# A change to a kernel

A Trainium2 kernel in raw Bass. Each change is traced through the code before it is run; then its result is given, and at the end why.

## The inputs

From the reference program:

~~~python
D_MODEL = 1024
BATCH = 1
SEQ = 256
DEPTH = 2
GRID_W = 64
CTX_LEN = 256
EPS = 1e-6
F32 = jnp.float32
MLA_HEADS = 4
MLA_Q_RANK = 256
MLA_KV_RANK = 128
MLA_NOPE = 64
MLA_ROPE = 32
MLA_V = 64
MLA_QK = MLA_NOPE + MLA_ROPE
Q_BLOCK = 128
ROPE_BASE = 10000.0
HG_HEADS = 4
HG_DK = 64
HG_DV = 64
ML_HEADS = 4
ML_DK = 64
ML_DV = 64
RT_HEADS = 4
RT_DK = 64
RT_DV = 64
CHUNK = 64
N_BRANCH = 4
BRANCH_W = 256
D_FF = 4 * D_MODEL
IN_SIZES = (
    MLA_Q_RANK, MLA_KV_RANK, MLA_ROPE,
    HG_HEADS * HG_DK, HG_HEADS * HG_DV, HG_HEADS * HG_DK, HG_HEADS * HG_DK, HG_HEADS * HG_DV,
    ML_HEADS * ML_DK, ML_HEADS * ML_DK, ML_HEADS * ML_DV, ML_HEADS * ML_DV, 4 * ML_HEADS,
    RT_HEADS * RT_DK, RT_HEADS * RT_DK, RT_HEADS * RT_DV, RT_HEADS * RT_DV,
    N_BRANCH * D_MODEL,
)
IN_WIDTH = sum(IN_SIZES)
kernel_name = 'hybrid_mla_hgrn2_mlstm_retention_dit'
~~~

The reference program's inputs, by name, type and shape:

~~~text
x: float32 [1, 256, 1024]
c: float32 [1, 1024]
ctx: float32 [1, 256, 1024]
c_ctx: float32 [1024]
w_mod: float32 [2, 1024, 6144]
b_mod: float32 [2, 6144]
norm1_g: float32 [2, 1024]
norm2_g: float32 [2, 1024]
w_in: float32 [2, 1024, 7856]
mla_qa_g: float32 [2, 256]
mla_kva_g: float32 [2, 128]
w_uq: float32 [2, 256, 384]
w_ukv: float32 [2, 128, 512]
mla_qn_g: float32 [2, 96]
mla_kn_g: float32 [2, 96]
hg_lb_raw: float32 [2, 256]
hg_norm_g: float32 [2, 64]
ml_gate_b: float32 [2, 16]
ml_norm_g: float32 [2, 64]
rt_decay_logit: float32 [2, 2, 4]
rt_norm_g: float32 [2, 64]
w_branch: float32 [2, 4, 256, 1024]
w_out: float32 [2, 1024, 1024]
w_ff1: float32 [2, 1024, 4096]
w_ff2: float32 [2, 4096, 1024]
~~~

## The kernel

This version passes the check below. Parts that the changes do not touch are left out, as marked.

~~~python
from contextlib import ExitStack
import concourse.bass as bass
from concourse import mybir
ALU = mybir.AluOpType
ACT = mybir.ActivationFunctionType
F32 = mybir.dt.float32
F32R = mybir.dt.float32r
BF16 = mybir.dt.bfloat16
U16 = mybir.dt.uint16
AX_X = mybir.AxisListType.X
P = 128
D = 1024
KD = D // P
# ... lines 14 to 26 left out
IN_COLS = {
    "ql": (0, 256), "kv": (256, 416),
    "hq": (416, 672), "hv": (672, 928), "hff": (928, 1184), "hfb": (1184, 1440), "hg": (1440, 1696),
# ... lines 30 to 43 left out
    def up(self, event):
        self.count += 1
        self.events[event] = self.count
        return self.sem, 1
    def at(self, event):
        return self.sem, self.reached.get(event, 1)
# ... lines 50 to 60 left out
def pack_of(key):
    _, l, b = key
# ... lines 63 to 67 left out
FIRST = 4
FIRST_TILES = [(name, j) for name in ("hff", "hfb") for j in range(2)]
# ... lines 70 to 73 left out
PARTED = [("in", n) for n in ("hff", "hfb", "hv", "hg", "mq", "mk", "mv", "mo", "rq", "rk", "rv", "rg")]
# ... lines 75 to 95 left out
def ff_product(l, f, j=1):
    kind, _, b, *half = ff_block(l, f)
# ... lines 98 to 100 left out
def weight_plan():
    plan = []
    for l in range(DEPTH):
        for n in ("hff", "hfb", "hq", "hv", "hg", "mq", "mk", "mv", "mo", "mg", "rq", "rk", "rv", "rg"):
# ... lines 105 to 124 left out
for _n, _w in (("ident", 128), ("ones", 128), ("upto", 128), ("from", 128), ("rotm", 128),
               ("rotr", 128), ("eps", 1), ("sel", 32), ("sel16", 16)):
# ... lines 127 to 130 left out
TB["pair"] = (1920, 1920 + 7 * 128)
NTB = 2816
NTR = 4 * 512 + 512
def build(nc, io, reached):
    with ExitStack() as ctx:
        def sb(name, cols, dt=F32):
            return ctx.enter_context(nc.sbuf_tensor(name, [P, cols], dt))
        signals = {}
        def signal(name):
            signals[name] = Signal(ctx.enter_context(nc.semaphore(name)), reached.get(name, {}))
            return signals[name]
        whi = [sb(f"whi{i}", KD * 256, F32R)[:, :] for i in range(2)]
        tf = sb("tf", NTF)
        tb = sb("tb", NTB, BF16)
        pair_mask = tb[:, TB["pair"][0]:TB["pair"][1]].bitcast(U16)
        par = sb("par", 2 * NPAR)
        SQ = sb("SQ", 2 * T)[:, :].rearrange("p (a t) -> p a t", a=2)
        RS = sb("RS", 2 * T)[:, :].rearrange("p (a t) -> p a t", a=2)
# ... lines 149 to 154 stand in the diff
        lden = sb("lden", 16)
        cs = sb("cs", KD * 2)
        wide = sb("wide", KD * 46)[:, :].rearrange("p (k c) -> p k c", k=KD)
        mrow = sb("mrow", 256)[:, :]
        modt = sb("modt", 2 * 96)
        coef = sb("coef", 2 * 32)
        lbt = sb("lbt", 16)
        small = sb("small", 256)
        sm = sb("sm", 64)
        with ExitStack() as shared:
            H, OUT, ACC, arena, X, ring = [shared.enter_context(nc.sbuf_tensor(name, [P, units * T], F32))
                                  for name, units in (("H", KD), ("OUT", 4), ("ACC", KD), ("arena", 45), ("X", KD),
                                                      ("ring", SLOTS * SLOT // T))]
        parts = ctx.enter_context(nc.sbuf_tensor("parts", [P, (3 * KD + 4 + 45 + SLOTS * SLOT // T) * T], F32R))
        X = X[:, :].rearrange("p (k t) -> p k t", k=KD)
        H = H[:, :].rearrange("p (k t) -> p k t", k=KD)
        ACC = ACC[:, :].rearrange("p (k t) -> p k t", k=KD)
        OUT = OUT[:, :].rearrange("p (n j t) -> p n j t", n=2, j=2)
# ... lines 173 to 175 left out
        def tab(name, rows=P):
            a, b = TF[name]
            return tf[0:rows, a:b]
# ... lines 179 to 185 left out
        modv = modt[:, :].rearrange("p (l m s) -> p l m s", l=2, m=48)
# ... lines 187 to 204 left out
        M_HI, M_LO = [part(i, KD).rearrange("p (k t) -> p k t", k=KD) for i in (0, 65)]
# ... lines 206 to 253 left out
        QL_SQ = [SQ[:, 1, :], RS[:, 0, :]]
# ... lines 255 to 267 left out
        s_first = [signal(f"first_modulation_loaded{i}") for i in range(2 * FIRST)]
# ... lines 269 to 273 left out
        s_sq = signal("squares")
        s_sum = signal("squares_summed")
        s_nrm = signal("normed")
# ... lines 277 to 339 left out
        for n, key in enumerate(plan):
            slot_count[n % SLOTS] += 16 * len(sources(key))
            ready.append(slot_count[n % SLOTS])
        def weights(pe, key, cols=None):
# ... lines 344 to 348 left out
        def read(eng, name):
            eng.wait_ge(*product.at(name))
            return bank_of(name)
        def freed(name, sig, event):
            new_frees[name] = (sig, event)
# ... lines 354 to 359 left out
        def _(pe):
            turn = [0]
            holder = {}
            def bank(name, fixed=None):
                b = ROTATING + fixed if fixed is not None else turn[0] % ROTATING
                turn[0] += fixed is None
                before = holder.get(b)
                if before is not None and frees:
                    sig, event = frees[before]
                    pe.wait_ge(*signals[sig].at(event))
                holder[b] = name
                new_banks[name] = b
                return PS[b]
            def dense(name, w, cols, rhs, kt, n, m=P):
                ps = bank(name)
# ... lines 375 to 378 left out
            def split(l, part):
                kind, c = part[0], 256
                if kind == "in":
                    a, b = IN_COLS[part[1]]
                    c = b - a
                return [w[:, 0:KD * c].rearrange("p (k c) -> p k c", k=KD) for w in (high_of(part), low_of(l, part))]
            def parted(key, l, part, j, x_hi, x_lo, n, first=None, m=P):
                w_hi, w_lo = split(l, part)
                ps = bank(key)
                c = slice(j * P, j * P + m)
                for k in range(KD):
# ... lines 390 to 393 left out
                    pe.matmul(ps[0:m, 0:n], w_hi[:, k, c], x_hi[:, k, 0:n], start=(k == 0), stop=False)
                    pe.matmul(ps[0:m, 0:n], w_hi[:, k, c], x_lo[:, k, 0:n], start=False, stop=False)
                    last = pe.matmul(ps[0:m, 0:n], w_lo[:, k, c], x_hi[:, k, 0:n], start=False, stop=(k == KD - 1))
                last.then_inc(*product.up(key))
            def value_step(l, name, j, k, ps):
                w_hi, w_lo = split(l, ("in", name))
                t = slice(j * P, (j + 1) * P)
                if j == 0 and k % 4 == 0:
                    pe.wait_ge(*s_ml.at(("w", l, ("in", name), k // 4)))
                pe.matmul(ps[:, 0:256], M_HI[:, k, t], w_hi[:, k, :], start=(k == 0), stop=False)
                pe.matmul(ps[:, 0:256], M_HI[:, k, t], w_lo[:, k, :], start=False, stop=False)
                last = pe.matmul(ps[:, 0:256], M_LO[:, k, t], w_hi[:, k, :], start=False, stop=(k == KD - 1))
                if k == KD - 1:
                    last.then_inc(*product.up((name, l, j)))
            def proj(l, name, j):
# ... lines 409 to 411 left out
                if name in VALUES:
                    ps = bank(key)
                    for k in range(KD):
                        value_step(l, name, j, k, ps)
                else:
                    parted(key, l, ("in", name), j, M_HI, M_LO,
                           nt if name in ("hq", "hg", "mq", "mo", "rq", "rg", "ql") else T,
                           m=32 if (name, j) == ("kv", 1) else P)
            def gate_products(l):
                new_last[("in", l, "mg")] = ("mgp", l)
                pe.wait_ge(*s_ml.at(("mg", l)))
                ps = bank(("mgp", l))
                for k in range(KD):
                    for x in (M_HI, M_LO):
                        last = pe.matmul(ps[0:32, :], MG_W[:, k, :], x[:, k, :], start=(k == 0 and x is M_HI),
                                         stop=(k == KD - 1 and x is M_LO))
                last.then_inc(*product.up(("mgp", l)))
            def gate_columns(l):
                pe.wait_ge(*s_pa.at(("mgc", l)))
                ps = bank(("mg", l, 0))
                for i in range(4):
                    last = pe.matmul(ps[:, i * 16:(i + 1) * 16], SG[0:32, 0, i * P:(i + 1) * P], tab("sel16", 32),
# ... lines 434 to 441 left out
            def modulation(key):
# ... lines 443 to 445 left out
                ps = bank(("mrow", pack), fixed=1) if i == 0 else PS[ROTATING + 1]
                modulate_rows(ps, w, i, i == 0, key == pack_end(pack)).then_inc(*product.up(key))
                new_last[key] = key
            def modulation_columns(pack):
                n = pack[2]
                pe.wait_ge(*s_row.at(("row", pack)))
                ps = bank(("mcol", pack))
                for j in range(2):
                    last = pe.matmul(ps[:, j * 2 * n:(j + 1) * 2 * n], mrow[:, j * P:(j + 1) * P], tab("sel")[:, 0:2 * n],
                                     start=True, stop=True)
                last.then_inc(*product.up(("mcol", pack)))
            def first_rows(i):
                if i == 0:
                    pe.wait_ge(*s_sil.at("wide"))
                ps = bank(("mrow", i), fixed=-2 + i % 2)
                for x in range(2):
                    pe.wait_ge(s_first[2 * i + x].sem, 16)
                    last = modulate_rows(ps, first_block(2 * i + x), x, x == 0, x == 1)
                last.then_inc(*product.up(("mrow", i)))
            def first_columns(i):
                pe.wait_ge(*s_row.at(("row", i)))
                ps = bank(("mcol", i), fixed=1)
                for j in range(2):
                    a = 256 * (i % 2) + j * P
# ... lines 470 to 511 stand in the diff
                last.then_inc(*product.up(key))
            def merge(l, n, ms=range(KD)):
                nt = T if l == 0 else LAT
                last_round = 1 if l == 0 else 0
                for m in ms:
                    j, i = divmod(m, 2)
                    slot = weights(pe, ("gate", l, n, j))
                    wb = slot[:, 2048:2560].rearrange("p (k c) -> p k c", k=2)
                    parted(("gt", l, n, m), l, ("gate", n, j), i, M_HI, M_LO, nt)
# ... lines 521 to 528 left out
            def branch_turn(n, l, g):
                pe.wait_ge(*s_ov.at(("on", n, l, g)))
                ps = bank(("ot", n, l, g))
                for j in range(2):
                    for i in range(2):
                        last = pe.transpose(ps[:, (2 * j + i) * P:(2 * j + i + 1) * P],
                                            RS[:, g, (2 * i + j) * P:(2 * i + j + 1) * P], tab("ident"))
                last.then_inc(*product.up(("ot", n, l, g)))
            def hgrn_level(l, L):
# ... lines 538 to 545 left out
                for c in range(nch):
                    if L and c % 2 == 0:
                        pe.wait_ge(*s_hm.at(("mask", l, L, c // 2)))
                    ps = bank(("hl", l, L, c))
                    w = 64 if 0 < L <= 32 else P
                    for h in range(HEADS):
                        for x in range(0, P, w):
                            t = slice(c * P + x, c * P + x + w)
# ... lines 554 to 556 left out
            def hgrn_cross(l):
                nseg = 2 if l == 0 else 1
                pe.wait_ge(*s_hd.at(("dec", l, 128)))
                for j in range(2):
                    for d in range(2):
                        ps = bank(("h128", l, j, d))
                        r = slice(64 * d, 64 * d + 64)
# ... lines 564 to 573 left out
                for h in range(HEADS):
                    ps = bank(("h256", l, h))
# ... lines 576 to 579 left out
            def hgrn_values(l):
# ... lines 581 to 584 left out
                for g in range(rounds):
                    ps = bank(("o", HG, l, g), fixed=g)
                    for i in range(2):
                        for h in range(HEADS):
                            for step in range(done, done + steps):
                                j, k = divmod(step, KD)
                                if k == 0:
                                    pv = bank(("rv", l, j))
# ... lines 593 to 610 left out
            def mlstm_rows(l):
                pe.wait_ge(*s_lv.at(("before", l, 1, 3)))
                ps = bank(("lF", l))
                out = ps[:, 0:32].rearrange("p (s d h) -> p s d h", s=4, d=2)
                pe.matmul(ps[:, 0:32], tab("ones"), lbefore.rearrange("p s d h -> p (s d h)"), start=True, stop=False)
                pe.matmul(out[:, :, 0, :], tab("upto"), logf[:, :, 0, :], start=False, stop=False)
                last = pe.matmul(out[:, :, 1, :], tab("from"), logf[:, :, 1, :], start=False, stop=True)
                last.then_inc(*product.up(("lF", l)))
            def mlstm_turn(l):
                for r, src in enumerate((GP, FP)):
                    pe.wait_ge(*s_lv.at(("cols", l, r)))
                    ps = bank(("lT", l, r))
                    for s in range(4):
                        last = pe.transpose(ps[0:64, s * P:(s + 1) * P], src[:, s, :], tab("ident"))
                    last.then_inc(*product.up(("lT", l, r)))
            def scores3(key, l, k, q, h):
                r = 64 * (h % 2)
                for b in range(3 if l == 0 else 2):
                    ps = bank((key, l, h, b))
# ... lines 630 to 635 left out
            def mlstm(l):
                nt = T if l == 0 else LAT
                pe.wait_ge(*s_lv.at(("rows", l)))
                ps = bank(("lm", l))
                for s in range(nt // P):
                    last = pe.transpose(ps[:, s * 64:(s + 1) * 64], RS[0:64, 1, s * P:(s + 1) * P],
                                        tab("ident", 64)[:, 0:64])
                last.then_inc(*product.up(("lm", l)))
                for h in range(HEADS):
                    for d in range(2):
                        ps = bank(("lM", l, h, d))
                        one = tab("ident")[32 * d:32 * d + 4, 32 * d + h:32 * d + h + 1].broadcast_to([4, P])
                        pe.matmul(ps[:, 0:nt], one, RS[32 * d:32 * d + 4, 0, 0:nt],
# ... lines 649 to 654 left out
            def mlstm_values(l, h):
                for d in range(2):
                    ps = bank(("lo", l, h, d))
# ... lines 658 to 669 left out
            def retention_turn(l):
                pe.wait_ge(*s_pv.at(("rk", l, 1)))
                for x, src in enumerate((RQ, RK)):
                    ps = bank(("rr", l, x))
                    pe.matmul(ps[:, :].rearrange("p (j t) -> p j t", j=2), tab("rotr"), src[:, :, 0:LAT],
                              start=True, stop=True).then_inc(*product.up(("rr", l, x)))
            def retention(l):
                merge(l, ML, ML_FILL[0])
                pe.wait_ge(*s_rv.at(("rot", l, 1)))
                outs = [bank(("o", RT, l, g), fixed=g) for g in range(2 if l == 0 else 1)]
# ... lines 680 to 695 left out
            def mla_heads(l):
# ... lines 697 to 699 left out
                ps = bank(("kvs", l))
                for s in range(4):
                    last = pe.matmul(ps[:, s:s + 1], SQ[:, 0, s * P:(s + 1) * P], tab("ones")[:, 0:1],
# ... lines 703 to 705 left out
                ps = bank(("qls", l))
                for s in range(nq):
                    for j in range(2):
                        last = pe.matmul(ps[:, s:s + 1], QL_SQ[j][:, s * P:(s + 1) * P], tab("ones")[:, 0:1],
# ... lines 710 to 713 left out
                spread(("kvb", l), aroot[:, 0:4], 4)
                spread(("qlb", l), aroot[:, 4:8], nq)
# ... lines 716 to 720 left out
                for h in range(HEADS):
                    ps = bank(("ak", l, h))
                    pe.matmul(ps[0:64, :], w[:, h, 0, :], AKV, start=True, stop=True)\
                        .then_inc(*product.up(("ak", l, h)))
                for s in range(4):
                    ps = bank(("av", l, s))
# ... lines 727 to 745 left out
            def mla_scores(l, h, g):
                if h + g == 0:
                    pe.wait_ge(*s_av.at(("rope", l, 1, 1)))
                for i in range(2):
                    q0 = g * LAT + i * P
                    k0 = 0 if g == 0 else LAT
                    ps = bank(("as", l, h, g, i))
                    pe.matmul(ps[:, 0:T - k0], AQ[0:QK, h, q0:q0 + P], AK[0:QK, h, k0:T], start=True, stop=True)\
                        .then_inc(*product.up(("as", l, h, g, i)))
            def mla_values(l, h, g, n):
                s0 = 0 if g == 0 else 2
                for i in range(2):
                    pe.wait_ge(*s_aa.at(("exp", l, h, g, i)))
                    ps = bank(("at", l, h, g, i))
                    for s in range(s0, 4):
                        last = pe.transpose(ps[:, s * P:(s + 1) * P], AP_[2 * (n % 2) + i][:, (s - s0) * P:(s - s0 + 1) * P],
                                            tab("ident"))
                    last.then_inc(*product.up(("at", l, h, g, i)))
            def mla_output(l, h, g, n):
                s0 = 0 if g == 0 else 2
                pe.wait_ge(*s_aa.at(("pt", l, h, g, 1)))
                ps = bank(("o", MLA, l, g), fixed=g) if h == 0 else PS[ROTATING + g]
# ... lines 768 to 770 left out
            def ff_multiply(l, f):
                nt = T if l == 0 else LAT
                kind, _, b, *half = ff_block(l, f)
                kt, width = (KD, 256) if kind == "ff1" else (16, P)
                w_hi, w_lo = [w.rearrange("p (k c) -> p k c", k=kt) for w in ff_parts(l, f)]
                x_hi, x_lo = (H_HI, H_LO) if kind == "ff1" else (HID_HI, HID_LO)
                for j in range(width // P):
                    key = ff_product(l, f, j)
                    ps = bank(key)
                    c = slice(j * P, (j + 1) * P)
                    for k in range(kt):
# ... lines 782 to 785 left out
                        pe.matmul(ps[:, 0:nt], w_hi[:, k, c], x_hi[:, k, 0:nt], start=(k == 0), stop=False)
                        pe.matmul(ps[:, 0:nt], w_hi[:, k, c], x_lo[:, k, 0:nt], start=False, stop=False)
                        last = pe.matmul(ps[:, 0:nt], w_lo[:, k, c], x_hi[:, k, 0:nt], start=False, stop=(k == kt - 1))
                    last.then_inc(*product.up(key))
            def ff_first(l):
                nt = T if l == 0 else LAT
                tiles = [(f, j, bank(ff_product(l, f, j))) for f in range(2) for j in range(2)]
                for k in range(KD):
                    pe.wait_ge(*s_h.at(("h", l, 1, k)))
                    for f, j, ps in tiles:
                        w_hi, w_lo = [w.rearrange("p (k c) -> p k c", k=KD)[:, k, j * P:(j + 1) * P] for w in ff_parts(l, f)]
                        if j == 0 and k % 4 == 0:
                            pe.wait_ge(*s_wlo.at((l, f, k // 4)))
                        pe.matmul(ps[:, 0:nt], w_hi, H_HI[:, k, 0:nt], start=(k == 0), stop=False)
                        pe.matmul(ps[:, 0:nt], w_lo, H_HI[:, k, 0:nt], start=False, stop=False)
                    pe.wait_ge(*s_hl.at(("hl", l, k)))
                    for f, j, ps in tiles:
                        w_hi = ff_parts(l, f)[0].rearrange("p (k c) -> p k c", k=KD)[:, k, j * P:(j + 1) * P]
                        last = pe.matmul(ps[:, 0:nt], w_hi, H_LO[:, k, 0:nt], start=False, stop=(k == KD - 1))
# ... lines 805 to 807 left out
            for l in range(DEPTH):
                nt = T if l == 0 else LAT
                rounds = range(2 if l == 0 else 1)
                if l == 0:
                    first_rows(0)
                norm_sum(l, 0)
                first_products(l)
                def fill(tiles):
                    for name, j in tiles:
# ... lines 817 to 888 left out
        def _(sp):
# ... lines 890 to 904 left out
            def load_first(i):
                for x in range(2):
                    a = (i + FIRST * x) * 2048
# ... lines 908 to 916 left out
            for n in range(3, len(plan)):
# ... lines 918 to 923 left out
                if plan[n] == ("in", 1, "hq"):
                    for i, ks in enumerate((slice(0, 6), slice(6, KD))):
# ... lines 926 to 941 left out
        def _(act):
            def square(l, w, k):
# ... lines 944 to 948 left out
                act.activation(ACC[:, k, 0:n], X[:, k, 0:n], ACT.Square, scale=D ** -0.5)\
                    .then_inc(*s_sq.up(("sq", l, w, k)))
            def norm(l, w):
                n = T if (w == 0 or l == 0) else LAT
                if w == 0 and l:
                    part_high(l, ("in", "hff"))
                    part_high(l, ("in", "hfb"))
                for k in range(KD) if w or l == 0 else [KD - 1]:
                    if w == 1 and k in (0, 2, 4):
                        part_high(l, ("out", 1 + k // 2))
                    square(l, w, k)
                    if w == 1 and k in (4, 6):
# ... lines 961 to 975 stand in the diff
                    for s in range(n // LAT):
# ... lines 977 to 984 stand in the diff
                if i >= 2:
                    act.wait_ge(*product.at(("mcol", i - 2)))
                act.activation(SQ[:, 0, 256 * (i % 2):256 * (i % 2) + 256], ps[:, 0:256], ACT.Copy)\
                    .then_inc(*s_row.up(("row", i)))
            def modulation_rows(pack):
                act.wait_ge(*product.at(pack_end(pack)))
                if PACKS.index(pack):
                    act.wait_ge(*product.at(("mcol", PACKS[PACKS.index(pack) - 1])))
                freed(("mrow", pack), "modulation_rows", ("row", pack))
# ... lines 994 to 1012 left out
            def merged_high(l, ks):
                nt = T if l == 0 else LAT
                for k in ks:
                    act.wait_ge(*s_ma.at(("acc", l, MLA, k)))
                    act.activation(A_HI[:, k, 0:nt], ACC[:, k, 0:nt], ACT.Copy).then_inc(*s_mh.up(("a", l, k)))
            def split_high(l, f):
# ... lines 1019 to 1023 left out
                for x in range(2):
                    a = slice(1024 * x, 1024 * (x + 1))
                    act.activation(ff_parts(l, f)[0][:, a], raw[:, a], ACT.Copy).then_inc(*s_whi.up((l, f, x)))
            def hidden(l, m):
# ... lines 1028 to 1030 left out
                if m >= 2:
                    act.wait_ge(*s_fp.at(("sq", l, m - 2)))
                r = RS[:, m % 2, 0:nt]
# ... lines 1034 to 1038 left out
            def evac(l, name, j):
                nt = T if l == 0 else LAT
                key = (name, l, j)
                if name in ("hff", "hfb"):
                    ps = read(act, key)
                    r = 0 if name == "hff" else 64
# ... lines 1045 to 1080 left out
            def branch(n, l):
# ... lines 1082 to 1092 left out
                for g in rounds:
                    act.wait_ge(*s_ov.at(("sum", n, l, g)))
                    act.activation(broot[:, g, :], bsum[:, g, :], ACT.Sqrt, bias=tab("eps"), scale=1.0 / HD)\
# ... lines 1096 to 1110 left out
            def log_sigmoid_parts(a, b, src):
# ... lines 1112 to 1115 left out
                last = act.activation(b, a, ACT.Ln, bias=1.0)
# ... lines 1117 to 1155 left out
            def mla_latents(l):
# ... lines 1157 to 1178 left out
                act.activation(aroot[:, 0:4], ps[:, 0:4], ACT.Sqrt, bias=tab("eps"), scale=1.0 / 128)\
# ... lines 1180 to 1182 left out
                act.activation(aroot[:, 4:4 + nt // P], ps[:, 0:nt // P], ACT.Sqrt, bias=tab("eps"), scale=1.0 / 256)\
                    .then_inc(*s_aa.up(("qlrt", l)))
            def mla_head_norms(l):
# ... lines 1186 to 1198 left out
                for x in range(2):
                    n = nt if x == 0 else T
                    for h in range(HEADS):
# ... lines 1202 to 1207 left out
                        act.activation(AP_[h][0:QK, 0:n], ps[0:QK, 0:n], ACT.Ln, bias=tab("eps", QK))\
# ... lines 1209 to 1214 left out
            def mla_exp(l, h, g, n):
                w = T if g == 0 else LAT
                for i in range(2):
# ... lines 1218 to 1223 left out
                    act.activation(AP_[c][:, 0:w], ps[:, 0:w], ACT.Exp, bias=sm[:, 52 + c:53 + c], scale=QK ** -0.5,
# ... lines 1225 to 1242 left out
            for l in range(DEPTH):
# ... lines 1244 to 1248 left out
                for name in ("hff", "hfb", "hq"):
# ... lines 1250 to 1310 left out
                    if m > 0 and l + 1 < DEPTH:
                        square(l + 1, 0, m - 1)
                    if 0 < f and f + 2 < FF_STEPS:
                        split_high(l, f + 2)
                    if first:
                        hidden(l, 2 * ff_block(l, f)[2] + 1)
                    if f in FF_PACKS and l == 0:
                        modulation_rows(FF_PACKS[f])
        @block.vector
# ... lines 1320 to 1336 stand in the diff
                        first_modulation(k // 2)
# ... lines 1338 to 1345 stand in the diff
            def input_low(l, w, k):
                n = T if (w == 0 or l == 0) else LAT
                raw, high, low = (NR, H_HI, H_LO) if w else (ACC, M_HI, M_LO)
                dve.wait_ge(*s_h.at(("h", l, w, k)))
                if l and not w:
                    dve.wait_ge(s_spill[k // 6].sem, 16)
                for s in range(n // LAT):
                    a = slice(s * LAT, (s + 1) * LAT)
                    last = dve.scalar_tensor_tensor(out=low[:, k, a], in0=raw[:, k, a],
                                                    scalar=modv[:, l, 24 * w + k, s:s + 1], in1=high[:, k, a],
                                                    op0=ALU.add, op1=ALU.subtract)
                last.then_inc(*s_hl.up((("ml", "hl")[w], l, k)))
            def sum_square(l, w, k):
                n = T if (w == 0 or l == 0) else LAT
                dve.wait_ge(*s_sq.at(("sq", l, w, k)))
                if k > 1:
                    dve.wait_ge(*s_sum.at(("sum", l, w, k - 1)))
                dve.tensor_tensor(ACC[:, 0, 0:n], ACC[:, 0, 0:n], ACC[:, k, 0:n], ALU.add)\
                    .then_inc(*s_sum.up(("sum", l, w, k)))
            def part_low(l, part):
                i = place[part_key(l, part)]
                raw = ring[:, (i % SLOTS) * SLOT:(i % SLOTS + 1) * SLOT]
                hi, lo = high_of(part), low_of(l, part)
                a, b = IN_COLS[part[1]] if part[0] == "in" else (0, 256)
                h = KD * (b - a) // 2
                for x in range(2):
                    c = slice(h * x, h * (x + 1))
                    dve.wait_ge(*s_mh.at(("w", l, part, x)))
                    dve.tensor_tensor(lo[:, c], raw[:, c], hi[:, c], ALU.subtract).then_inc(*s_ml.up(("w", l, part, x)))
# ... lines 1375 to 1380 left out
            def merged_low(l, ks):
                nt = T if l == 0 else LAT
                for k in ks:
                    dve.wait_ge(*s_mh.at(("a", l, k)))
                    dve.tensor_tensor(A_LO[:, k, 0:nt], ACC[:, k, 0:nt], A_HI[:, k, 0:nt], ALU.subtract)\
                        .then_inc(*s_ml.up(("a", l, k)))
            def split_low(l, f):
# ... lines 1388 to 1390 left out
                for x in range(2):
                    a = slice(1024 * x, 1024 * (x + 1))
# ... lines 1393 to 1395 left out
            def hidden(l, m):
                nt = T if l == 0 else LAT
                dve.wait_ge(*s_f1.at(("high", l, m)))
                dve.wait_ge(*s_fp.at(("sq", l, m)))
                dve.tensor_tensor(HID_LO[:, m % 16, 0:nt], SG[:, m % 3, 0:nt], HID_HI[:, m % 16, 0:nt], ALU.subtract)\
                    .then_inc(*s_f2.up(("hid", l, m)))
            def first_modulation(i):
                ps = read(dve, ("mcol", i))
                freed(("mcol", i), "modulation", ("first", i))
                m = modv[:, 0, 0:16, :].rearrange("p (x q j) s -> p q j x s", x=2, q=FIRST)[:, i]
                b = prm(0, "bmod")[:, 0:16].rearrange("p (x q j) -> p q j x", x=2, q=FIRST)[:, i]
# ... lines 1407 to 1409 left out
                k = slice(2 * i, 2 * i + 2)
                dve.scalar_tensor_tensor(out=coefv[:, 0, 0, k], in0=modv[:, 0, 8 + 2 * i:10 + 2 * i, :], scalar=1.0,
                                         in1=prm(0, "g1")[:, k].unsqueeze(2).broadcast_to([P, 2, 2]),
                                         op0=ALU.add, op1=ALU.mult).then_inc(*s_mod.up(("coef", 0, 0, i)))
                dve.wait_ge(*s_mod.at(("coef", 0, 0, i)))
            def modulation(pack):
# ... lines 1416 to 1418 left out
                m = slice(2 * b, 2 * b + 2 * n)
                dve.tensor_tensor(modv[:, l, m, :].rearrange("p (x j) s -> p j x s", j=2),
# ... lines 1421 to 1423 left out
                for w, scale in ((0, 4), (1, 16)):
                    if (l or w) and b <= scale < b + n:
# ... lines 1426 to 1428 left out
                        dve.scalar_tensor_tensor(out=coefv[:, l, w], in0=modv[:, l, 24 * w + 8:24 * w + 16, :], scalar=1.0,
                                                 in1=prm(l, ("g1", "g2")[w]).unsqueeze(2).broadcast_to([P, KD, 2]),
                                                 op0=ALU.add, op1=ALU.mult).then_inc(*s_mod.up(("coef", l, w)))
                        dve.wait_ge(*s_mod.at(("coef", l, w)))
            def evac(l, name, j):
# ... lines 1434 to 1448 left out
                elif name == "mk":
                    ps = read(dve, key)
                    last = dve.tensor_scalar(LK[:, j, :], ps[:, :], HD ** -0.5, None, ALU.mult)
# ... lines 1452 to 1459 left out
            def hgrn_gates(l):
                for name in ("hff", "hfb"):
# ... lines 1462 to 1465 left out
                for h in range(HEADS):
                    dve.tensor_scalar(KT[:, h, :], KT[:, h, :], oml[:, h:h + 1], None, ALU.mult)
                    last = dve.tensor_scalar(FT[:, h, :], FT[:, h, :], oml[:, h:h + 1], lb[:, h:h + 1], ALU.mult, ALU.add)
                last.then_inc(*s_hd.up(("kf", l)))
            def hgrn_place(l, L):
                if l == 0 and L == 1:
                    dve.wait_ge(s_masks.sem, 16)
                for c in range(4 if l == 0 else 2):
# ... lines 1474 to 1476 left out
                    if L == 0:
                        last = dve.tensor_tensor(PT[:, :, c, :], src, tab("ident").unsqueeze(1).broadcast_to([P, 4, P]),
                                                 ALU.mult)
# ... lines 1480 to 1486 left out
            def hgrn_decay0(l):
# ... lines 1488 to 1490 left out
                dve.tensor_tensor(QT[:, :, 0:nt], QT[:, :, 0:nt], FT[:, :, 0:nt], ALU.mult)\
                    .then_inc(*s_hd.up(("decq", l, 1)))
            def hgrn_decay(l, L):
# ... lines 1494 to 1504 left out
                def scale(a, rows, t0, t1, side):
# ... lines 1506 to 1509 left out
                    return dve.tensor_tensor(v, v, f, ALU.mult)
                fw, bw = slice(0, 64), slice(64, 128)
# ... lines 1512 to 1521 left out
                dve.tensor_tensor(F_AT[2 * L], f[:, :, :, 0], f[:, :, :, 1], ALU.mult).then_inc(*s_hd.up(("gate", l, 2 * L)))
# ... lines 1523 to 1528 left out
            def branch(n, l):
                gain = prm(l, {HG: "hgn", ML: "mln", RT: "rtn"}[n]) if n != MLA else None
                rounds = range(2 if l == 0 else 1)
                for g in rounds:
# ... lines 1533 to 1535 left out
                    dve.tensor_reduce(bsum[:, g, :], SQ[:, g, :].rearrange("p (x f) -> p x f", f=HD), AX_X, ALU.add)\
                        .then_inc(*s_ov.up(("sum", n, l, g)))
                for g in rounds:
# ... lines 1539 to 1549 left out
                    dve.reciprocal(r, r).then_inc(*s_ov.up(("orc", n, l, g)))
# ... lines 1551 to 1553 left out
                    dve.tensor_tensor(RS[:, g, :].rearrange("p (x f) -> p x f", f=HD),
                                      src.rearrange("p (x f) -> p x f", f=HD),
                                      r.unsqueeze(2).broadcast_to([P, 8, HD]), ALU.mult)\
                        .then_inc(*s_ov.up(("on", n, l, g)))
                if n in (HG, ML):
                    part_low(l, ("gate", n, 0))
# ... lines 1560 to 1615 left out
            def mlstm_rows(l):
# ... lines 1617 to 1622 left out
                dve.memset(RS[rows, 0, :], 0.0).then_inc(*s_lv.up(("mz", l)))
# ... lines 1624 to 1634 left out
                dve.tensor_tensor(RS[rows, 1, :], ps[rows, :], RS[rows, 0, :], ALU.add).then_inc(*s_lv.up(("rows", l)))
# ... lines 1636 to 1661 left out
            def mlstm_out(l, h):
                n = 4 if l == 0 else 2
                for d in range(2):
# ... lines 1665 to 1675 left out
                    dve.reciprocal(t, t).then_inc(*s_lv.up(("rcp", l, h, d)))
# ... lines 1677 to 1691 left out
            def retention_turn(l):
                for x, src in enumerate((RQ, RK)):
# ... lines 1694 to 1698 left out
                    dve.tensor_tensor(tmp, ps[:, :].rearrange("p (j t) -> p j t", j=2),
                                      RSIN.unsqueeze(1).broadcast_to([P, 2, LAT]), ALU.mult).then_inc(*s_rv.up(("sin", l, x)))
# ... lines 1701 to 1721 left out
            def mla_latents(l):
# ... lines 1723 to 1728 left out
                dve.reciprocal(aroot[:, 0:4 + nt // P], aroot[:, 0:4 + nt // P]).then_inc(*s_av.up(("rec", l)))
# ... lines 1730 to 1732 left out
                dve.scalar_tensor_tensor(out=AKV, in0=AKV, scalar=prm(l, "kva"), in1=ps[:, :],
                                         op0=ALU.mult, op1=ALU.mult).then_inc(*s_av.up(("kvn", l)))
# ... lines 1735 to 1752 left out
            def mla_head_norms(l):
                nt = T if l == 0 else LAT
                merge(l, ML, [2, 3])
                for x in range(2):
                    src = (AQ, AK)[x]
                    n = nt if x == 0 else T
                    for h in range(HEADS):
                        dve.wait_ge(*s_aa.at(("hrt", l, x, h)))
                        dve.scalar_tensor_tensor(out=src[0:QK, h, 0:n], in0=src[0:QK, h, 0:n],
                                                 scalar=prm(l, ("qn", "kn")[x], QK), in1=AP_[h][0:QK, 0:n],
                                                 op0=ALU.mult, op1=ALU.mult).then_inc(*s_av.up(("hn", l, x, h)))
# ... lines 1764 to 1788 left out
            def residual(l, product_key, event):
                nt = T if l == 0 else LAT
                _, _, w, m = event
# ... lines 1792 to 1813 left out
            dve.tensor_scalar(lbt[:, 12:16], lbt[:, 4:8], -1.0, 1.0, ALU.mult, ALU.add).then_inc(*s_mod.up("oml"))
# ... lines 1815 to 1907 left out
        def _(pool):
            def masks(l, L):
# ... lines 1910 to 1913 left out
                for g in range(nch // 2):
# ... lines 1915 to 1917 left out
                    pool.tensor_tensor(*v, m, ALU.mult).then_inc(*s_hm.up(("mask", l, L, g)))
# ... lines 1919 to 1927 left out
            def hidden(l, m):
# ... lines 1929 to 1933 left out
                pool.tensor_tensor(SG[:, m % 3, 0:nt], r, r, ALU.mult).then_inc(*s_fp.up(("sq", l, m)))
# ... lines 1935 to 2105 left out
~~~

## The check

Each version is built for the chip and then run in the instruction-level simulator with its race detector on. The run must end, and the outputs must be finite and agree with the reference within bounds. A version can fail by a data race, a semaphore race, a deadlock, NaN or inf, wrong values, a read of memory that it has not written, or a refusal by the build. The simulator fills memory that was never written with NaN and refuses most reads of bytes that still belong to an earlier tile.

## Change 1, to the kernel above

~~~diff
--- before.py
+++ after.py
@@ -149,6 +149,7 @@
         SG = sb("SG", 3 * T)[:, :].rearrange("p (a t) -> p a t", a=3)
         zero4 = sb("zero4", 4)[:, :]
         aroot = sb("aroot", 8 + 32)
+        norm_root = aroot[:, 8:12]
         bsum = sb("bsum", 16)[:, :].rearrange("p (g x) -> p g x", g=2)
         broot = sb("broot", 16)[:, :].rearrange("p (g x) -> p g x", g=2)
         asum = sb("asum", 16)[:, :].rearrange("p (g x) -> p g x", g=2)
@@ -470,42 +471,40 @@
                     last = pe.matmul(ps[:, 4 * j:4 * j + 4], SQ[:, 0, a:a + P], tab("sel")[:, 0:4], start=True, stop=True)
                 last.then_inc(*product.up(("mcol", i)))
             def first_products(l):
-                tiles = [(bank((name, l, j)), name, slice(j * P, (j + 1) * P)) for name, j in FIRST_TILES]
+                tiles = [(bank((name, l, j)), name, j) for name, j in FIRST_TILES]
                 if l == 0:
                     first_columns(0)
-                    first_rows(1)
                 for k in range(KD):
+                    pair = k // 2 + 1 if l == 0 and k % 2 == 0 and k // 2 + 1 < FIRST else None
+                    if pair:
+                        first_rows(pair)
                     pe.wait_ge(*s_h.at(("h", l, 0, k)))
-                    for ps, name, c in tiles:
-                        w_hi, w_lo = split(l, ("in", name))
+                    for ps, name, j in tiles:
+                        w_hi, w_lo = [w[:, k, j * P:(j + 1) * P] for w in split(l, ("in", name))]
                         if k % 4 == 0:
                             pe.wait_ge(*s_ml.at(("w", l, ("in", name), k // 4)))
-                        pe.matmul(ps[:, :], w_hi[:, k, c], M_HI[:, k, :], start=(k == 0), stop=False)
-                        pe.matmul(ps[:, :], w_lo[:, k, c], M_HI[:, k, :], start=False, stop=False)
+                        pe.matmul(ps[:, :], w_hi, M_HI[:, k, :], start=(k == 0), stop=False)
+                        pe.matmul(ps[:, :], w_lo, M_HI[:, k, :], start=False, stop=False)
+                    if pair:
+                        first_columns(pair)
                     pe.wait_ge(*s_hl.at(("ml", l, k)))
-                    for (ps, name, c), (_, j) in zip(tiles, FIRST_TILES):
-                        last = pe.matmul(ps[:, :], split(l, ("in", name))[0][:, k, c], M_LO[:, k, :],
-                                         start=False, stop=(k == KD - 1))
+                    for ps, name, j in tiles:
+                        w_hi = split(l, ("in", name))[0][:, k, j * P:(j + 1) * P]
+                        last = pe.matmul(ps[:, :], w_hi, M_LO[:, k, :], start=False, stop=(k == KD - 1))
                         if k == KD - 1:
                             last.then_inc(*product.up((name, l, j)))
                             new_last[("in", l, name)] = (name, l, j)
-                    if l == 0 and k % 2 == 0 and k // 2 + 1 < FIRST:
-                        first_columns(k // 2 + 1)
-                    if l == 0 and k % 2 == 1 and k // 2 + 2 < FIRST:
-                        first_rows(k // 2 + 2)
             def norm_sum(l, w):
                 n = T if (w == 0 or l == 0) else LAT
                 ps = bank(("ss", l, w), fixed=0)
-                if l == 0 and w == 0:
-                    for k in range(KD):
-                        pe.wait_ge(*s_sq.at(("sq", l, w, k)))
-                        last = pe.matmul(ps[:, 0:n], tab("ones"), ACC[:, k, 0:n], start=(k == 0), stop=(k == KD - 1))
-                else:
-                    pe.wait_ge(*s_sum.at(("sum", l, w, KD - 1)))
-                    last = pe.matmul(ps[:, 0:n], tab("ones"), ACC[:, 0, 0:n], start=True, stop=True)
+                pe.wait_ge(*s_sum.at(("sum", l, w, KD - 1)))
+                for i in range(n // P):
+                    last = pe.matmul(ps[:, i:i + 1], ACC[:, 0, i * P:(i + 1) * P], tab("ones")[:, 0:1], start=True, stop=True)
                 last.then_inc(*product.up(("ss", l, w)))
-            def spread(key, columns, nt, m=P):
-                ps = bank(key)
+                pe.wait_ge(*s_sum.at(("recip", l, w)))
+                spread(("rs", l, w), norm_root, n // P, fixed=0)
+            def spread(key, columns, nt, m=P, fixed=None):
+                ps = bank(key, fixed)
                 for s in range(nt):
                     last = pe.matmul(ps[0:m, s * P:(s + 1) * P], columns[:, s:s + 1].broadcast_to([P, m]),
                                      tab("ident"), start=True, stop=True)
@@ -961,15 +960,13 @@
                         split_high(l, k // 2 - 2)
                 if l == 0 and w == 0:
                     first_rows(0)
+                ps = read(act, ("ss", l, w))
+                freed(("ss", l, w), "squares", ("rt", l, w))
+                act.activation(norm_root[:, 0:n // P], ps[:, 0:n // P], ACT.Sqrt, bias=tab("eps")).then_inc(*s_sq.up(("rt", l, w)))
+                shift = modv[:, l, 24 * w:24 * w + KD, :]
+                if l == 0 and w == 0:
                     part_high(l, ("in", "hff"))
                     part_high(l, ("in", "hfb"))
-                ps = read(act, ("ss", l, w))
-                freed(("ss", l, w), "squares", ("rt", l, w))
-                r = RS[:, 0, 0:n]
-                act.activation(r, ps[:, 0:n], ACT.Sqrt, bias=tab("eps")).then_inc(*s_sq.up(("rt", l, w)))
-                shift = modv[:, l, 24 * w:24 * w + KD, :]
-                if l == 0 and w == 0:
-                    first_rows(1)
                 high, raw = (H_HI, NR) if w else (M_HI, ACC)
                 for k in range(KD):
                     act.wait_ge(*s_nrm.at(("n", l, w, k)))
@@ -977,8 +974,8 @@
                         a = slice(s * LAT, (s + 1) * LAT)
                         last = act.activation(high[:, k, a], raw[:, k, a], ACT.Identity, bias=shift[:, k, s:s + 1])
                     last.then_inc(*s_h.up(("h", l, w, k)))
-                    if l == 0 and w == 0 and k % 2 == 1 and k // 2 + 2 < FIRST:
-                        first_rows(k // 2 + 2)
+                    if l == 0 and w == 0 and k % 2 == 0 and k // 2 + 1 < FIRST:
+                        first_rows(k // 2 + 1)
             def first_rows(i):
                 ps = read(act, ("mrow", i))
                 freed(("mrow", i), "modulation_rows", ("row", i))
@@ -1320,17 +1317,17 @@
         def _(dve):
             def norm(l, w):
                 n = T if (w == 0 or l == 0) else LAT
-                if l or w:
-                    sum_square(l, w, KD - 1)
+                for k in [KD - 1] if l or w else range(1, KD):
+                    sum_square(l, w, k)
                 if l == 0 and w == 0:
                     for i in range(2):
                         dve.wait_ge(s_input[i].sem, 16)
+                dve.wait_ge(*s_sq.at(("rt", l, w)))
+                dve.reciprocal(norm_root[:, 0:n // P], norm_root[:, 0:n // P]).then_inc(*s_sum.up(("recip", l, w)))
+                rs = read(dve, ("rs", l, w))
+                freed(("rs", l, w), "normed", ("n", l, w, KD - 1))
+                if l == 0 and w == 0:
                     first_modulation(0)
-                    part_low(l, ("in", "hff"))
-                    part_low(l, ("in", "hfb"))
-                dve.wait_ge(*s_sq.at(("rt", l, w)))
-                dve.reciprocal(RS[:, 0, 0:n], RS[:, 0, 0:n]).then_inc(*s_sum.up(("recip", l, w)))
-                dve.wait_ge(*s_sum.at(("recip", l, w)))
                 raw = NR if w else ACC
                 for k in range(KD):
                     if l == 0 and w == 0 and k and k % 2 == 0:
@@ -1338,8 +1335,11 @@
                     for s in range(n // LAT):
                         a = slice(s * LAT, (s + 1) * LAT)
                         last = dve.scalar_tensor_tensor(out=raw[:, k, a], in0=X[:, k, a], scalar=coefv[:, l, w, k, s:s + 1],
-                                                        in1=RS[:, 0, a], op0=ALU.mult, op1=ALU.mult)
+                                                        in1=rs[:, a], op0=ALU.mult, op1=ALU.mult)
                     last.then_inc(*s_nrm.up(("n", l, w, k)))
+                    if l == 0 and w == 0 and k == 1:
+                        part_low(l, ("in", "hff"))
+                        part_low(l, ("in", "hfb"))
                     if k:
                         input_low(l, w, k - 1)
                 input_low(l, w, KD - 1)
~~~

### Trace

**Step 1. The diff, hunk by hunk.**
- Hunk 1: `norm_root` names `aroot[:, 8:12]`, inside the 40 columns of `aroot`. No allocation is added.
- Hunk 2, `first_products`: tiles carry `j`; `first_rows(pair)` stands at the head of even k, and `first_columns(pair)` moves ahead of the `("ml", l, k)` wait.
- Hunk 2, `norm_sum`: waits for the sum, writes 2 or 4 one-column products to fixed bank 0, waits `recip`, then spreads `("rs", l, w)` into fixed bank 0. `spread` gains `fixed`.
- Hunk 3: ACT takes the root over `n // P` columns into `norm_root`; both `part_high` calls follow it; the early `first_rows(1)` goes.
- Hunk 4: ACT's `first_rows(1..3)` come after k = 0, 2, 4.
- Hunk 5: DVE sums all squares for l = 0, w = 0, reciprocates `norm_root`, reads `rs`, then runs `first_modulation(0)`.
- Hunk 6: `in1` is PSUM `rs`; `part_low` twice at k = 1.

**Step 2. Does the new sum have the right shape and value?** The lhsT is `ACC[:, 0, i*P:(i+1)*P]`, [128, 128]; the rhs is `tab("ones")[:, 0:1]`. The product is [128 tokens, 1], the sum over the partitions. Square's `scale=D ** -0.5` makes it the mean. For n = 512, i runs 0 to 3 and fills columns 0 to 3; for n = 256, columns 0 and 1. Each product has `start=True`, which by the Trainium skill's PSUM page clears only the bank's written bits, not data; none accumulates later, so earlier columns keep their values. `mla_heads` uses the same operand form in printed lines.

**Step 3. Is the spread right?** lhsT is column s broadcast over m, rhs the identity, so out[m, x] = column[x]: token `s*P + x` on every partition, which is what `rs[:, a]` needs. At n = 256, `s` is 0 and 1, and `a` is only 0:256. At n = 512, `a` ends at 512, and `spread` wrote 4 × 128 columns. No unwritten column is read.

**Step 4. Are the squares ordered for l = 0, w = 0?** ACT emits `("sq",0,0,k)` for k = 0 to 7. DVE's `sum_square(1)` waits sq 1, whose count covers sq 0 from the same FIFO engine. k = 2 waits sq 2 and sum 1; k = 7 waits sq 7 and sum 6, so the read-after-write on `ACC[:, 0]` has its semaphore wait each time, as the VectorE page demands. PE waits `("sum",0,0,7)`. For other norms only k = 7 is summed here, and PE's old branch waited on that same event, so the earlier sums are elsewhere.

**Step 5. Can norm overwrite ACC too soon?** At w = 0 `raw` is ACC, and DVE writes `ACC[:, 0]` at k = 0. PE reads it for `ss`; ACT's `read(act, ("ss", l, w))` waits for that product, and DVE waits `("rt", l, w)` first. That chain orders it.

**Step 6. Does fixed bank 0 get written while it is being read?** `bank(("ss",...), fixed=0)` waits for the former holder's release. ACT reads `ss` and raises `rt`. DVE waits `rt`, reciprocates, raises `recip`. PE waits `recip`, and `bank` waits `rt` again because `freed(("ss", l, w), "squares", ("rt", l, w))` is registered. The `rs` writes then follow ACT's read. DVE reads after `read(dve, ("rs", l, w))`. The bank's next holder waits `("n", l, w, KD - 1)` on "normed", which is raised by DVE's last reader of `rs`, so the last read is covered. Meanwhile `first_columns` uses fixed bank 1, `mrow` banks `ROTATING - 2` and `- 1`: other banks.

**Step 7. Is `norm_root` safe in `aroot`?** ACT writes it, DVE rewrites it after `rt`, PE reads after `recip`. The next norm's ACT write waits for its own `ss`, issued on PE after the previous spread; the skill's TensorE page says matmuls complete in order. The printed uses of `aroot` reach only columns 0:8: `aroot[:, 0:4]`, `aroot[:, 4:8]`, `aroot[:, 4:4 + nt // P]` and `reciprocal(aroot[:, 0:4 + nt // P])`. Users of 8:40 would be in left-out lines.

**Step 8. Could the start of l = 0 deadlock?**
- PE: `first_rows(0)`, ss, wait recip, rs, `first_columns(0)`. ACT: squares, `first_rows(0)` giving row 0, root, then `part_high` twice. DVE: sums, `rt`, recip, `rs`, then `first_modulation(0)`, which needs mcol 0; PE needs row 0 for it, already issued by ACT ahead of the root.
- DVE k = 0 raises n 0. ACT, past `part_high`, gives h 0, then `first_rows(1)`, whose mrow 1 PE issued before its h 0 wait.
- DVE k = 1 raises n 1, runs `part_low` on halves ACT already issued, then `input_low(0)`, with h 0 present.
- PE k = 0 has h 0 and the low weights, multiplies, does `first_columns(1)` on row 1, then waits ml 0, which DVE gives at k = 1.
- DVE k = 2 runs `first_modulation(1)`: mcol 1 needs only what exists. n 2 follows.

**Step 9. Middle and last trips.** PE k = 1 waits h 1, then ml 1, which DVE gives at its k = 2 after n 2. PE k = 2 issues `first_rows(2)`, waits h 2; ACT after h 2 waits mcol 0 and gives row 2; PE issues `first_columns(2)` before the ml 2 wait. DVE k = 3 gives ml 2; k = 4 needs mcol 2. Had `first_columns` remained after the ml wait, it would also have been met, by DVE k = 3. PE k = 4 does pair 3 in the same manner, its low halves x = 1 done since DVE k = 1; DVE k = 6 reads mcol 3. At k = 6, 3 + 1 is not below `FIRST`, so pair is None. No cycle appears.

**Step 10. SQ reuse.** Row 2 overwrites columns 0:256 of `SQ[:, 0]` after ACT waits mcol 0; row 3 overwrites 256:512 after mcol 1. The bank-1 holder mcol i waits `("first", i - 1)` through `frees`.

**Step 11. Removed waits and aliases.** DVE's wait on `recip` went with its read of `RS[:, 0]`; PE has it now, and DVE's read is gated by `rs`. `M_LO = part(65)` covers units 65 to 72, after H 8, OUT 4, ACC 8 and arena 45, and thus lies over X. `input_low(k - 1)` overwrites `X[:, k - 1]` only after DVE's own n k - 1 read: it waits h k - 1, which ACT raises after its n k - 1 wait. `s_input` waits remain before `first_modulation`. The place of `low_of` is in left-out lines; moving `part_low` later on DVE crosses only n 0 and n 1, which touch ACC and X.

**Step 12. Operand legality.** `scalar_tensor_tensor` has one PSUM tensor, `rs`, with X in SBUF; VectorE may take one. The output is SBUF. ACT reads PSUM and writes fp32 SBUF. PE reads SBUF only.

**Step 13. Weighing.** No printed line gives a race, a cycle or a wrong value. The riskiest access is PE's rewrite of fixed bank 0 with `rs` while ACT might read `ss`; `pe.wait_ge(*s_sum.at(("recip", l, w)))`, behind DVE's `rt` wait, closes it. What remains open is unseen use of `aroot[:, 8:12]` and of `low_of`. The forecast is a pass.

Verdict before the run: it passes the check (chance of passing: 85 in 100).

### Result

The version passed the check. It also gave the right result on a Trainium2 chip.

## Why change 1 passed

A near version deadlocked:

~~~text
DeadlockException: Deadlock detected!
simulate(): machine quiescent with 32 timeline(s) still parked — deadlock:
  core 0 I-10298: parked on SemWait { wait: SyncWait { sync_type: semaphore, id: 100, ant_name: Some("product"), wait_mode: sem_ge_imm, wait_value: Some(5), wait_reg: None }, receive_overhead_ns: 8 }
  core 0 I-12099: parked on SemWait { wait: SyncWait { sync_type: semaphore, id: 100, ant_name: Some("product"), wait_mode: sem_ge_imm, wait_value: Some(4), wait_reg: None }, receive_overhead_ns: 7 }
[cut]
~~~

From that version to this one (the hunks that bear on the fault; 3 others are left out):

~~~diff
--- before.py
+++ after.py
@@ -472,27 +472,27 @@
                 last.then_inc(*product.up(("mcol", i)))
             def first_products(l):
-                tiles = [(bank((name, l, j)), name, slice(j * P, (j + 1) * P)) for name, j in FIRST_TILES]
+                tiles = [(bank((name, l, j)), name, j) for name, j in FIRST_TILES]
                 if l == 0:
                     first_columns(0)
-                    first_rows(1)
                 for k in range(KD):
+                    pair = k // 2 + 1 if l == 0 and k % 2 == 0 and k // 2 + 1 < FIRST else None
+                    if pair:
+                        first_rows(pair)
                     pe.wait_ge(*s_h.at(("h", l, 0, k)))
-                    for ps, name, c in tiles:
-                        w_hi, w_lo = split(l, ("in", name))
+                    for ps, name, j in tiles:
+                        w_hi, w_lo = [w[:, k, j * P:(j + 1) * P] for w in split(l, ("in", name))]
                         if k % 4 == 0:
                             pe.wait_ge(*s_ml.at(("w", l, ("in", name), k // 4)))
-                        pe.matmul(ps[:, :], w_hi[:, k, c], M_HI[:, k, :], start=(k == 0), stop=False)
-                        pe.matmul(ps[:, :], w_lo[:, k, c], M_HI[:, k, :], start=False, stop=False)
+                        pe.matmul(ps[:, :], w_hi, M_HI[:, k, :], start=(k == 0), stop=False)
+                        pe.matmul(ps[:, :], w_lo, M_HI[:, k, :], start=False, stop=False)
+                    if pair:
+                        first_columns(pair)
                     pe.wait_ge(*s_hl.at(("ml", l, k)))
-                    for (ps, name, c), (_, j) in zip(tiles, FIRST_TILES):
-                        last = pe.matmul(ps[:, :], split(l, ("in", name))[0][:, k, c], M_LO[:, k, :],
-                                         start=False, stop=(k == KD - 1))
+                    for ps, name, j in tiles:
+                        w_hi = split(l, ("in", name))[0][:, k, j * P:(j + 1) * P]
+                        last = pe.matmul(ps[:, :], w_hi, M_LO[:, k, :], start=False, stop=(k == KD - 1))
                         if k == KD - 1:
                             last.then_inc(*product.up((name, l, j)))
                             new_last[("in", l, name)] = (name, l, j)
-                    if l == 0 and k % 2 == 0 and k // 2 + 1 < FIRST:
-                        first_columns(k // 2 + 1)
-                    if l == 0 and k % 2 == 1 and k // 2 + 2 < FIRST:
-                        first_rows(k // 2 + 2)
             def norm_sum(l, w):
                 n = T if (w == 0 or l == 0) else LAT
@@ -503,7 +503,7 @@
                 last.then_inc(*product.up(("ss", l, w)))
                 pe.wait_ge(*s_sum.at(("recip", l, w)))
-                spread(("rs", l, w), norm_root, n // P)
-            def spread(key, columns, nt, m=P):
-                ps = bank(key)
+                spread(("rs", l, w), norm_root, n // P, fixed=0)
+            def spread(key, columns, nt, m=P, fixed=None):
+                ps = bank(key, fixed)
                 for s in range(nt):
                     last = pe.matmul(ps[0:m, s * P:(s + 1) * P], columns[:, s:s + 1].broadcast_to([P, m]),
@@ -968,5 +966,6 @@
                 shift = modv[:, l, 24 * w:24 * w + KD, :]
                 if l == 0 and w == 0:
-                    first_rows(1)
+                    part_high(l, ("in", "hff"))
+                    part_high(l, ("in", "hfb"))
                 high, raw = (H_HI, NR) if w else (M_HI, ACC)
                 for k in range(KD):
@@ -1324,11 +1323,10 @@
                     for i in range(2):
                         dve.wait_ge(s_input[i].sem, 16)
-                    first_modulation(0)
-                    part_low(l, ("in", "hff"))
-                    part_low(l, ("in", "hfb"))
                 dve.wait_ge(*s_sq.at(("rt", l, w)))
                 dve.reciprocal(norm_root[:, 0:n // P], norm_root[:, 0:n // P]).then_inc(*s_sum.up(("recip", l, w)))
                 rs = read(dve, ("rs", l, w))
                 freed(("rs", l, w), "normed", ("n", l, w, KD - 1))
+                if l == 0 and w == 0:
+                    first_modulation(0)
                 raw = NR if w else ACC
                 for k in range(KD):
~~~

The place most easily broken is DVE's start of layer 0. `first_modulation(0)` reads `("mcol", 0)`, which PE produces in `first_columns(0)`, inside `first_products`. The new `norm_sum` stops PE before that, at `pe.wait_ge(*s_sum.at(("recip", l, w)))`. DVE must therefore raise `recip` before it waits for mcol 0. This version does: the `dve.reciprocal(norm_root...)` line comes first, then `rs = read(...)`, then `first_modulation(0)`.

The near version called `first_modulation(0)` ahead of the `rt` wait and the reciprocal. DVE waited for mcol 0, PE for `recip`, each behind the other.

The message fits. If no product precedes the loop in left-out lines, PE's events count mrow 0 = 1, ss = 2, rs = 3, mcol 0 = 4, mrow 1 = 5. I-12099, waiting for `product` at 4, is then likely DVE on mcol 0. I-10298, at 5, is likely ACT in its early `first_rows(1)`, a victim of the stalled PE. PE's own wait is not named in the printed part.

The old kernel was safe with the early call because its PE sum had no `recip` wait. The deciding rule comes from the code: each engine meets its waits in the order written. The printed part of the message shows two waits on `product` that fit the cycle, not the whole cycle.

The trace in hindsight. The forecast was right. Step 8 decided it: it puts `recip` before `first_modulation(0)` on DVE, which the near version lacked, and `first_columns(0)` after `rs` on PE, which the near version had too. Step 13 ranks the bank rewrite as riskiest; the near run points to this order instead.

Step 11 is false in "crosses only n 0 and n 1". `part_low` also moves behind the `rt` wait, the reciprocal of `norm_root` and the `rs` read.

Steps 7 and 11 left `aroot[:, 8:12]` and `low_of` to left-out lines; the simulator pass and the right chip result show no harm from either in those runs.

To carry over. When a producer engine gains a wait in the middle of its stream, list what it issues after that wait, and check that the engine meant to satisfy the wait does not first wait for any of those products.
